# A change to a kernel

A Trainium2 kernel in raw Bass. Each change is traced through the code before it is run; then its result is given, and at the end why.

## The inputs

From the reference program:

~~~python
D_MODEL = 1024
BATCH = 1
SEQ = 256
DEPTH = 2
N_MIXERS = 2
MLA_HEADS = 8
MLA_Q_RANK = 384
MLA_KV_RANK = 256
MLA_NOPE_DIM = 128
MLA_ROPE_DIM = 64
MLA_V_DIM = 128
ROPE_THETA = 10000.0
MOBA_HEADS = 8
MOBA_HEAD_DIM = D_MODEL // MOBA_HEADS
MOBA_BLOCK = 256
MOBA_TOP_K = 3
REL_BUCKETS = 32
REL_MAX_DISTANCE = 1024
D_FF = 4 * D_MODEL
Q_BLOCK = 128
RMS_EPS = 1e-6
N_MLA_LAYERS = (DEPTH + 1) // 2
N_MOBA_LAYERS = DEPTH // 2
DEPTH_2 = 1
GRID_W = 64
CTX_LEN = 256
EPS = 1e-6
NA_HEADS = 8
HEAD_DIM = 64
NA_WIDTH = NA_HEADS * HEAD_DIM
NA_ROWS = 8
NA_COLS = 16
SSD_HEADS = 8
SSD_HEAD_DIM = 64
SSD_WIDTH = SSD_HEADS * SSD_HEAD_DIM
SSD_GROUPS = 2
SSD_STATE = 128
SSD_CONV = 3
SSD_CHUNK = 128
GN = SSD_GROUPS * SSD_STATE
XBC_WIDTH = SSD_WIDTH + 2 * GN
MIX_WIDTH = NA_WIDTH + SSD_WIDTH
IN_WIDTH = 3 * NA_WIDTH + SSD_WIDTH + XBC_WIDTH + 2 * SSD_HEADS
D_FF_2 = 2816
FFN_CONV = 3
_drawn_inputs = setup_inputs
def setup_inputs(seed=0):
    out = dict(first_inputs(seed))
    for name, value in second_inputs(seed + 1).items():
        if name != "x":
            out[name + "_2"] = value
    return out
def setup_inputs(seed=0):
    import zlib
    import numpy as np
    out = dict(_drawn_inputs(seed))
    spreads = {}
    factors = {'mla_q_a_norm': 5.154,
     'mla_kv_a_norm': 3.461,
     'mla_q_nope_norm': 5.835,
     'mla_q_rope_norm': 8.0,
     'mla_k_nope_norm': 7.248,
     'mla_k_rope_norm': 8.0,
     'moba_q_norm': 8.0,
     'moba_k_norm': 8.0,
     'ctx_2': 5.284,
     'ada_b_2': 4.563,
     'norm1_w_2': 3.671,
     'rpb_2': 8.0,
     'ssd_conv_b_2': 57.518,
     'a_log_2': 3.469,
     'ssd_d_2': 64.0,
     'ssd_norm_w_2': 5.502,
     'norm2_w_2': 3.37,
     'ffn_conv_b_2': 35.345}
    for name, (base, spread) in spreads.items():
        noise = np.random.default_rng([zlib.crc32(name.encode()), seed]).standard_normal(out[name].shape)
        drawn = base * np.exp(spread * noise) if base else spread * noise
        out[name] = __import__('jax').numpy.asarray(drawn.astype(out[name].dtype))
    for name, factor in factors.items():
        out[name] = (out[name] * factor).astype(out[name].dtype)
    return out
~~~

## The kernel

This version passes the check below. Parts that the changes do not touch are left out, as marked.

~~~python
import math
from contextlib import ExitStack
import numpy as np
import concourse.bass as bass
from concourse import mybir
F32 = mybir.dt.float32
F32R = mybir.dt.float32r
I32 = mybir.dt.int32
ALU = mybir.AluOpType
ACT = mybir.ActivationFunctionType
AX = mybir.AxisListType
P = 128
T = 256
D = 1024
KD = D // P
# ... lines 16 to 34 left out
    at, out = 0, {}
# ... lines 36 to 41 left out
GEMMS = [("mla_in", 4, 4, 2), ("mla_uq", 4, 8, 1), ("mla_ukv", 2, 8, 1), ("mla_o", 4, 4, 2), ("mlp0", 32, 16, 1),
         ("qkv", 12, 12, 2), ("moba_o", 4, 4, 2), ("mlp1", 32, 16, 1),
         ("v", 2, 4, 2), ("dt", 1, 1, 1), ("xs", 2, 4, 1), ("bc", 2, 4, 1), ("q", 2, 2, 2), ("k", 2, 6, 1), ("z", 2, 2, 2),
         ("out", 4, 4, 2), ("glu", 22, 22, 1)]
def alternate(steps):
    seq = [(0, 0), (0, 1), (1, 0)]
    for s in range(1, steps):
        seq += [(0, s + 1)] if s + 1 < steps else []
        seq.append((1, s))
    return seq
SMALL = [("t5a", 6), ("h0", 4), ("t5b", 18), ("cT", 3), ("kpe", 1), ("qn", 4), ("qp", 2), ("kn", 4), ("att0", 24), ("m0", 4), ("d0", 4),
# ... lines 53 to 58 stand in the diff
        small[name] = at
        at += n
    chunk, unit, down = 0, 0, 0
    first_chunk, first_unit, released = {}, {}, []
    for name, n, units, group in GEMMS:
        first_chunk[name], first_unit[name] = chunk, unit
# ... lines 65 to 71 stand in the diff
                else:
                    released.append(("small", small[MLPS[name]] + 4))
        else:
            per = units * group // n
            for j in range(n):
                if (j + 1) % group:
                    down += 1
                    released.append(("down", down))
                else:
                    released.append(("gemm", unit + per * (j // group + 1)))
        chunk += n
        unit += units
        if name == "mlp0":
# ... lines 85 to 91 stand in the diff
            unit += 6
    return first_chunk, first_unit, released, small
MLPS = {"mlp0": "d0", "mlp1": "d1"}
GC, GU, RELEASED, SU = plan()
ROOTS = [(0, 2), (2, 8), (8, 40), (40, 48), (48, 56), (0, 2), (0, 2), (8, 40), (0, 2), (0, 2), (0, 2), (0, 2), (0, 2), (0, 2)]
HI0 = dict(h0=0, cT=4, m0=7, h1=11, m1=15, hc=19, hx=23, yT=27, m2=29)
LO = dict(h0=4, m0=8, h1=28, m1=32, hc=52, hx=56, m2=60)
# ... lines 99 to 105 stand in the diff
        seq.append(("P", h))
        if h + 3 < H:
            seq.append(("S", h + 3))
        seq.append(("O", h))
    return seq, {x: n for n, x in enumerate(seq)}
def window_order():
# ... lines 112 to 119 left out
    units, n = {}, 0
# ... lines 121 to 129 left out
def program(nc, weights, x_in, ctx_in, cols_in, rows_in, consts_in, select_in, pos_col_in, t5_pos_in, t5_cols_in, rpb_in, gates_dram,
            final_dram, t5_dram, out):
    with ExitStack() as stack:
# ... lines 133 to 138 left out
        acts = sbuf("acts", [P, 2, 2, 2048], F32R)
        x = sbuf("x", [P, 2, D])
        work = sbuf("work", [P, 6144])
        bias = sbuf("bias", [P, 4096])
# ... lines 143 to 147 left out
        stat = sbuf("stat", [P, 384])
        half = sbuf("half", [P, 48])
# ... lines 150 to 155 left out
        adac = sbuf("adac", [P, 80])
# ... lines 157 to 174 left out
        att = work[:, 0:4096]
        xn = view(work, 4096, 2, D)
# ... lines 177 to 192 left out
        ctx = view(work, 0, 2, D)
# ... lines 194 to 241 left out
        act_hi, act_lo = sem("activation_hi_ready"), sem("activation_lo_ready")
# ... lines 243 to 246 left out
        gemm_free = [sem(f"gemm_free{i}") for i in range(4)]
        small_ready = sem("small_ready")
        small_free = [sem(f"small_free{i}") for i in range(4)]
        dve_step, pool_step = sem("dve_step"), sem("pool_step")
        normed = sem("rows_normed")
        x_normed = [sem(f"x_normed{t}") for t in range(2)]
# ... lines 253 to 268 left out
        def gbank(u):
            return ps[u % 4]
        def sbank(u):
            return ps[4 + u % 4]
        def gemm_out(eng, u, i=None):
            eng.wait_ge(gemm_ready, u + 1 if i is None else 4 * i + (u + 1))
        def gemm_gone(eng, u):
            eng.wait_ge(gemm_free[u % 4], u // 4 + 1)
        def small_out(eng, u):
            eng.wait_ge(small_ready, u + 1)
        def small_gone(eng, u):
            eng.wait_ge(small_free[u % 4], u // 4 + 1)
# ... lines 281 to 283 left out
            def step(self, ins):
                ins.then_inc(self.sem, 1)
                self.n += 1
            def settle(self):
                self.eng.wait_ge(self.sem, self.n + self.turn)
# ... lines 289 to 295 left out
        def released(eng, c, i=None, per=0):
            kind, value = RELEASED[c]
            semaphore = {"gemm": gemm_ready, "down": down_used, "small": small_ready}[kind]
            eng.wait_ge(semaphore, value if i is None else per * i + value)
# ... lines 300 to 302 left out
                if 0 <= j < n:
                    return weights[name].shape[2]
        CHUNKS = GC["glu"] + KF2
        def quarters_of(n):
# ... lines 307 to 312 stand in the diff
        @block.sync
        def _(sp):
            sp.dma_start(x[:, :, :], x_in).then_inc(x_in_sb, 16)
            def load(name, j, i=None, pitch=0):
                c = GC[name] + j
                w, at = weights[name], j
                if c >= 2:
                    sp.wait_ge(lo_ready, c - 1 if i is None else pitch * i + (c - 1))
# ... lines 321 to 343 left out
            sp.wait_ge(gemm_ready, GU["mlp1"])
            sp.dma_start(ctx, ctx_in).then_inc(ctx_in_sb, 16)
            load_mlp("mlp1", 3, 3)
            sp.wait_ge(ada_used, 24)
            sp.dma_start(bias[:, :], rpb_in).then_inc(rpb_loaded, 16)
# ... lines 349 to 360 left out
            def load_down(step, i=None):
                if i is not None or step >= 2:
                    sp.wait_ge(down_lo, step - 1 if i is None else 4 * i + (step - 1))
# ... lines 364 to 366 left out
            sp.wait_ge(normed, 5)
# ... lines 368 to 381 left out
            for t in range(2):
                sp.wait_ge(out_ready, t + 1)
                sp.dma_start(out[:, t, :], xn[:, t, :]).then_inc(stored, 16)
            sp.wait_ge(stored, 32)
        @block.gpsimd
        def _(pool):
            pool.memset(half[:, :], -0.5).then_inc(pool_step, 1)
            pool.wait_ge(pool_step, 1)
            def roots(first, last):
                for n in range(first, last):
                    a, b = ROOTS[n]
                    pool.wait_ge(means_ready, n + 1)
                    pool.tensor_tensor(stat[:, a:b], stat[:, a:b], half[:, 0:b - a], ALU.pow).then_inc(roots_ready, 1)
# ... lines 395 to 398 left out
            pool.wait_ge(act_lo, LO["m0"])
# ... lines 400 to 402 left out
            for n in range(8):
# ... lines 404 to 409 left out
                for m, (dst, a, b) in enumerate(sums):
                    if m > 1:
                        pool.wait_ge(pool_step, CTX0 + 7 * (n // 2) + 3 * (n % 2) + m)
                    pool.tensor_tensor(dst, a, b, ALU.add).then_inc(pool_step, 1)
# ... lines 414 to 426 left out
        def _(pe):
            def small_start(u):
                if u >= 4:
                    pe.wait_ge(small_free[u % 4], u // 4)
            def gemm_start(u, i=None):
                if u >= 4:
                    pe.wait_ge(gemm_free[u % 4], u // 4 if i is None else i + u // 4)
            def weights_in(c, i=None, pitch=0):
                pe.wait_ge(lo_ready, c + 1 if i is None else pitch * i + (c + 1))
# ... lines 436 to 441 left out
            def flip(u, pieces, large=False):
                (gemm_start if large else small_start)(u)
                for at, src in pieces:
# ... lines 445 to 459 stand in the diff
                flip(SU[name] + n, [(P * f, x[:, t, (4 * half + f) * P:(4 * half + f + 1) * P]) for f in range(4)])
            def rows_units(c, u, kts, width, piece, lhs, group=1, i=None, pitch=0, between=None):
                pieces = range(0, width, piece)
# ... lines 463 to 491 left out
            def rows_of(which, kts=0):
                return [lambda k, t=t: act_pair(which, kts + k, t * P, P) for t in range(2)]
            def cols_unit(c, u, feats, which, i=None, pitch=0, start_=True):
                w = slot(c, KD, 256)
                gemm_start(u, i)
                for n, (f, wh) in enumerate(zip(feats, which)):
                    for k in range(KD):
# ... lines 499 to 511 stand in the diff
            def mlp(name, norm, steps, tiles, turns, after=None, then=None):
                c0, u0, d0 = GC[name], GU[name], SU[MLPS[name]]
                seq = alternate(steps)
                def up(n, s, i=None):
                    weights_in(c0 + n, i, 8)
# ... lines 517 to 523 stand in the diff
                    w = slot(c0 + n, tiles, D)
                    for half_ in range(2):
                        for t in range(2):
                            for k in range(tiles):
                                kt = (s % 2) * 2 + k
                                ins = product(sbank(d0 + 2 * half_ + t)[:, :], act_pair(1, kt, t * P, P),
                                              tuple(p[:, k, 512 * half_:512 * half_ + 512] for p in w),
                                              i is None and s == 0 and k == 0,
# ... lines 532 to 581 left out
            pe.wait_ge(act_lo, LO["h0"])
# ... lines 583 to 641 left out
            pe.wait_ge(act_lo, LO["h1"] - 2)
            with pe.Fori(0, 3) as i:
                for j in range(2):
                    rows_units(GC["qkv"] + 2 * j, GU["qkv"] + 2 * j, 4, 512, 512, rows_of(0), 2, i, 4,
                               between=lambda: pe.wait_ge(act_lo, LO["h1"]))
# ... lines 647 to 656 left out
                    .then_inc(small_ready, 1)
            causal_attention("att1", scores1, lambda t, h: qkv[:, t, 2 * D + h * P:2 * D + (h + 1) * P], H)
            for h in range(H):
                small_gone(pe, SU["att1"] + unit_c[("O", h)])
# ... lines 661 to 672 stand in the diff
                    n = GU["v"] + t + (0 if which else 2)
                    if c == 0:
                        gemm_start(n)
                    for k in range(4):
                        ins = product(gbank(n)[:, :], act_pair(which, 4 * (1 - c) + k, t * P, P),
                                      tuple(p[:, k, :] for p in slot(GC["v"] + c, 4, 512)),
                                      c == 0 and k == 0, c == 1 and k == 3)
                    if c:
                        ins.then_inc(gemm_ready, 1)
                if c == 0 and not which:
                    ins.then_inc(down_used, 1)
# ... lines 684 to 690 stand in the diff
            pe.wait_ge(act_lo, LO["hx"])
            values(0, 0)
            values(1, 0)
            both = rows_of(0) + rows_of(1)
# ... lines 695 to 697 left out
            w = slot(c, KD, 16)
# ... lines 699 to 850 left out
            pe.wait_ge(normed, 5)
            for n in range(2):
                flip(SU["yT"] + n, [(T * a + P * t, yrow[:, t, (2 * n + a) * P:(2 * n + a + 1) * P])
                                    for a in range(2) for t in range(2)])
            for p in range(4):
                gemm_gone(pe, GU["na_o"] + p)
# ... lines 857 to 867 stand in the diff
                pe.wait_ge(down_lo, s + 1 if i is None else 4 * i + (s + 1))
                at = 2 * (s % 2)
                for half_ in range(2):
                    for t in range(2):
                        ins = product(sbank(d0 + 2 * half_ + t)[:, :], act_pair(1, at, t * P, P),
                                      tuple(split_down[:, p, 512 * half_:512 * half_ + 512] for p in range(2)),
                                      i is None and s == 0, i is None and s == KF2 - 1)
                        if i is None and s == KF2 - 1:
# ... lines 876 to 889 left out
        def _(act):
# ... lines 891 to 896 left out
            def copy(out_, in_, scale=None):
                if scale is None:
                    return act.activation(out_, in_, ACT.Copy)
                return act.activation(out_, in_, ACT.Copy, scale=scale)
            def split_hi(c, i=None, pitch=0):
                loads = 16 * (c // 2 + 1)
                act.wait_ge(w_loaded[c % 2], loads if i is None else 8 * pitch * i + loads)
                n = chunk_width(c)
                copy(split[:, c % 2, 0, 0:n], raw[:, c % 2, 0:n]).then_inc(hi_ready, 1)
            def used(c, i=None, pitch=0):
                per = {"gemm": 4, "down": pitch // 2}.get(RELEASED[c][0], 0)
                released(act, c, i, per)
                if c + 2 < CHUNKS:
                    split_hi(c + 2, i, pitch)
            def empty(u, dst, n=512, scale=None, a=0):
                gemm_out(act, u)
                src = gbank(u)[:, a:a + n]
                copy(dst, src, scale).then_inc(gemm_free[u % 4], 1)
            def small_empty(u, dst, n=512, scale=None):
                small_out(act, u)
                copy(dst, sbank(u)[:, 0:n], scale).then_inc(small_free[u % 4], 1)
# ... lines 918 to 921 left out
            def pair_empty(u, dst, scale=None):
                small_out(act, u)
                copy(dst, halves(u), scale).then_inc(small_free[u % 4], 1)
            def cols_hi(name, which=0, ns=range(4)):
                for n in ns:
                    k, t = place(name, n)
                    if which:
                        gemm_gone(act, GU[name] + n)
# ... lines 930 to 935 stand in the diff
                        (small_gone if small else gemm_gone)(act, units + n)
                    else:
                        act.wait_ge(x_added, gated + n + 1)
                    t, a = n % 2, 512 * (n // 2)
                    act.activation(xn[:, t, a:a + 512], x[:, t, a:a + 512], ACT.Square,
                                   accum_out=stat[:, 72 + n:73 + n]).then_inc(x_sq, 1)
            def norm_second_tile(root):
                act.wait_ge(roots_ready, root)
                copy(xn[:, 1, :], x[:, 1, :], stat[:, 1:2]).then_inc(x_normed[1], 1)
# ... lines 945 to 958 left out
            def mlp(name, steps, turns, hidden, beside=None, peel=0):
                c0, seq = GC[name], alternate(steps)
# ... lines 961 to 973 left out
            def t5_evict(b):
                for n in range(6):
# ... lines 976 to 979 left out
                    act.activation(t5_rows(b)[:, 512 * n:512 * (n + 1)], sbank(u)[0:32, :], ACT.Identity,
                                   bias=t5c[0:32, 65:66]).then_inc(small_free[u % 4], 1)
# ... lines 982 to 1007 left out
            for n, fs in enumerate((2, 2, 1)):
# ... lines 1009 to 1013 left out
                ins.then_inc(act_hi, 1)
# ... lines 1015 to 1017 left out
            for name, dst, each, per in (("mla_uq", q0, 192, 2), ("mla_ukv", kv, 256, 4)):
                for m in range(8):
# ... lines 1020 to 1029 left out
                    copy(dst[:, t, 2 * each * p:2 * each * (p + 1)], gbank(u)[:, 0:2 * each])\
                        .then_inc(gemm_free[u % 4], 1)
# ... lines 1032 to 1041 left out
            def causal_attention(name, count):
                def probabilities(h):
                    b = h % 2
                    act.wait_ge(max_ready, count + h + 1)
                    for tile, a, n in ((1, 0, 256), (0, 256, 128)):
                        ins = act.activation(att[:, 1024 + 512 * b + a:1024 + 512 * b + a + n],
                                             att[:, 512 * b + a:512 * b + a + n], ACT.Exp,
                                             bias=stat[:, 56 + 2 * b + tile:57 + 2 * b + tile],
# ... lines 1050 to 1054 left out
                def head_out(h):
                    u = SU[name] + unit_c[("O", h)]
                    small_out(act, u)
                    copy(acts[:, 1, 0, h * T:(h + 1) * T], sbank(u)[:, 0:T]).then_inc(out_hi, 1)
# ... lines 1059 to 1065 left out
            for g in range(4):
                act.dma_start(bias[32 * g:32 * g + 32, 0:3072].rearrange("p (h c) -> p h c", h=H),
                              t5_dram[8 * g:8 * g + 8, :].rearrange("h (r c) -> r h c", c=384))\
                    .then_inc(t5_bias_in, 16)
            causal_attention("att0", 0)
            def all_used(name, n):
                for j in range(n):
# ... lines 1073 to 1079 stand in the diff
                    if name == "mlp0":
                        act.activation(hi, relu_t[:, s % 2, :], ACT.Square).then_inc(hidden_hi, 1)
                        return
                    act.activation(square_t[:, s % 2, :], relu_t[:, s % 2, :], ACT.Square).then_inc(squared, 1)
                    act.wait_ge(squared, s + 1 if i is None else 4 * i + (s + 1))
                    copy(hi, square_t[:, s % 2, :]).then_inc(hidden_hi, 1)
                mlp(name, 16, 3, hidden, beside, peel)
# ... lines 1087 to 1106 left out
            c0, u0 = GC["qkv"], GU["qkv"]
            with act.Fori(0, 2) as i:
                for j in range(4):
                    used(c0 + j, i, 4)
                    for m in range(j - 1, j + 1) if j % 2 else ():
# ... lines 1112 to 1114 left out
                        act.activation(att[:, 512 * (m % 2):512 * (m % 2) + 512], gbank(u)[:, :], ACT.Square,
                                       scale=stat[:, m % 2:m % 2 + 1]).then_inc(sq_ready, 1)
                        copy(qkv[:, m % 2, bass.ds(i * 1024 + 512 * (m // 2), 512)], gbank(u)[:, :],
                             stat[:, m % 2:m % 2 + 1])\
                            .then_inc(gemm_free[u % 4], 1)
            for j in range(4):
                used(c0 + 8 + j)
                for m in range(j - 1, j + 1) if j % 2 else ():
                    empty(u0 + 8 + m, qkv[:, m % 2, 2048 + 512 * (m // 2):2560 + 512 * (m // 2)],
                          scale=stat[:, m % 2:m % 2 + 1])
            for n in range(4):
                pair_empty(SU["q1"] + n, pair(q1T, n), col("moba_q"))
            for n in range(4):
# ... lines 1128 to 1147 stand in the diff
            conv_units = [(GU["xs"] + f, xsT[:, f, :], 512) for f in range(4)] \
                + [(GU["bc"] + g, BT[:, g, :], 512) for g in range(2)] \
                + [(GU["bc"] + 2 + g, CT[:, g, :], 256) for g in range(2)]
            def softplus():
                act.wait_ge(sp_abs, 1)
                act.activation(tmp(2), tmp(1), ACT.Exp, scale=-1.0).then_inc(sp_exp, 1)
# ... lines 1154 to 1157 left out
            for j in range(4):
# ... lines 1159 to 1161 left out
                for n in (2 * j, 2 * j + 1):
                    u, y, m = conv_units[n]
                    gemm_out(act, u)
                    act.activation(y, gbank(u)[:, 0:m], ACT.Identity, scale=col("conv_w", 3 * n + 1, 1),
                                   bias=col("conv_b", n, 1)).then_inc(conv_mid, 1)
# ... lines 1167 to 1171 left out
            for j in range(2):
# ... lines 1173 to 1175 left out
                copy(nkT[:, 2 * j:2 * j + 2, T:2 * T], gbank(u)[:, :].rearrange("p (a b) -> p a b", a=2))\
                    .then_inc(gemm_free[u % 4], 1)
            all_used("z", 2)
            for t in range(2):
                u = GU["z"] + t
                gemm_out(act, u)
                act.activation(sz[:, t, :], gbank(u)[:, :], ACT.Silu).then_inc(gemm_free[u % 4], 1)
# ... lines 1183 to 1186 left out
            act.activation(tmp(7), sbank(u)[:, 0:64], ACT.Exp).then_inc(small_free[u % 4], 1)
# ... lines 1188 to 1196 left out
            def pair_out(p):
                gemm_out(act, GU["na_o"] + p)
                copy(acts[:, 1, 0, p * T:(p + 1) * T], gbank(GU["na_o"] + p)[:, 0:T]).then_inc(out_hi, 1)
            for i in range(2 * H + 1):
                if i < 2 * H:
                    u = SU["na"] + unit_w[("S", i)]
                    act.wait_ge(max_ready, 2 * H + i + 1)
                    act.activation(att[:, 1024 + 512 * (i % 2):1536 + 512 * (i % 2)], sbank(u)[:, :], ACT.Exp,
                                   bias=stat[:, 56 + i % 2:57 + i % 2], accum_out=stat[:, 60 + i % 2:61 + i % 2])\
                        .then_inc(small_free[u % 4], 1)
                if i:
# ... lines 1208 to 1210 left out
                    copy(view(att, 2048 + 1024 * (h % 2), 4, T)[:, :, t * P:(t + 1) * P], halves(u, 4, P))\
                        .then_inc(small_free[u % 4], 1)
# ... lines 1213 to 1218 left out
            for n in range(2):
                u = SU["yT"] + n
                small_out(act, u)
                for a in range(2):
                    k = 4 + 2 * n + a
                    ins = copy(acts[:, 1, 0, k * T:(k + 1) * T], sbank(u)[:, T * a:T * (a + 1)],
                               col("ssd_norm", 2 * n + a, 1))
# ... lines 1226 to 1232 stand in the diff
                w = cols[:, bass.ds(12 * k + (CA["fconv_w"] + 3 * s + 1), 1)]
                bb = cols[:, bass.ds(4 * k + (CA["fconv_b"] + s), 1)]
                released(act, GC["glu"] + s, i, 4)
                act.activation(gact[:, b, :], gbank(u)[:, 0:T], ACT.Identity, scale=w, bias=bb).then_inc(glu_mid, 1)
                if s + 2 < KF2:
                    split_hi(GC["glu"] + s + 2, i, 4)
                act.wait_ge(glu_taps, 4 * k + (s + 1))
                act.activation(gact[:, b, :], gact[:, b, :], ACT.Silu).then_inc(glu_act, 1)
                act.wait_ge(gemm_free[u % 4], u // 4 + 1 + k)
                copy(acts[:, 1, 0, 512 * b:512 * b + T], prod_t[:, b, :]).then_inc(hidden_hi, 1)
# ... lines 1243 to 1245 left out
                copy(split_down[:, 0, :], raw_down[:, b, :]).then_inc(down_hi, 1)
# ... lines 1247 to 1254 left out
        def _(v):
# ... lines 1256 to 1274 left out
            def norm_rows(src, dst, junk):
# ... lines 1276 to 1279 left out
                for t in range(2):
                    v.tensor_scalar(dst[:, t, :], src[:, t, :], stat[:, t:t + 1], None, ALU.mult).then_inc(normed, 1)
            def means_of_x(norm):
                v.wait_ge(x_sq, 4 * norm)
# ... lines 1284 to 1293 stand in the diff
                step(v.tensor_tensor(stat[:, 4:6], stat[:, 0:2], stat[:, 0:2], ALU.mult))
                settle()
            def norm_x(norm):
                sum_squares_of_x(norm)
                v.tensor_scalar(xn[:, 0, :], x[:, 0, :], stat[:, 0:1], None, ALU.mult).then_inc(x_normed[0], 1)
            def split_lo(c, i=None, pitch=0):
                v.wait_ge(hi_ready, c + 1 if i is None else pitch * i + (c + 1))
                n = chunk_width(c)
                v.tensor_tensor(split[:, c % 2, 1, 0:n], raw[:, c % 2, 0:n], split[:, c % 2, 0, 0:n].bitcast(F32),
                                ALU.subtract).then_inc(lo_ready, 1)
            def used(c, i=None, pitch=0):
                if c + 2 < CHUNKS:
                    split_lo(c + 2, i, pitch)
# ... lines 1307 to 1309 left out
            def cols_scale(name, n, gain, shift=None, large=False):
                u, (k, _) = (GU if large else SU)[name] + n, place(name, n)
                free = (gemm_free if large else small_free)[u % 4]
                dst = quarters_of(n)
                (gemm_out if large else small_out)(v, u)
                src = (gbank if large else sbank)(u)[:, :].rearrange("p (a b) -> p a b", a=4)
                g = spread(gain[:, k:k + 4], 1, P)
                if shift is None:
                    v.tensor_tensor(dst, src, g, ALU.mult).then_inc(free, 1)
                else:
                    step(v.tensor_tensor(dst, src, g, ALU.mult))
                    settle()
                    v.tensor_tensor(dst, dst, spread(shift[:, k:k + 4], 1, P), ALU.add).then_inc(free, 1)
            def cols_lo(name, n, which=0):
                k, t = place(name, n)
                v.wait_ge(act_hi, HI0[name] + n + 1)
                v.tensor_tensor(tokens_of(which, 1, k, t), quarters_of(n), tokens_of(which, 0, k, t).bitcast(F32),
                                ALU.subtract).then_inc(act_lo, 1)
                if n == 3:
                    v.wait_ge(act_lo, LO[name])
            def cols_out(name, gain, shift=None):
                for n in range(5):
                    if n < 4:
# ... lines 1333 to 1338 stand in the diff
                for a in range(tiles):
                    at = (k0 + a) * T
                    ins = v.scalar_tensor_tensor(acts[:, 1, 1, at:at + T], sbank(u)[:, a * T:(a + 1) * T],
                                                 gain[:, a:a + 1], acts[:, 1, 0, at:at + T].bitcast(F32),
                                                 ALU.mult, ALU.subtract)
                    if a < tiles - 1:
                        step(ins)
                ins.then_inc(small_free[u % 4], 1)
            def add_scaled(u, n):
                half, t = n // 2, n % 2
                dst = x[:, t, 512 * half:512 * (half + 1)]
                small_out(v, u)
                v.scalar_tensor_tensor(dst, sbank(u)[:, :], stat[:, 4 + t:5 + t], dst, ALU.mult, ALU.add)\
                    .then_inc(small_free[u % 4], 1)
            def add_units(units, ns, small=False, gate=None):
                free, bank = (small_free, sbank) if small else (gemm_free, gbank)
                for n in ns:
                    u, half, t = units + n, n // 2, n % 2
                    dst = x[:, t, 512 * half:512 * (half + 1)]
                    (small_out if small else gemm_out)(v, u)
                    if gate is None:
                        v.tensor_tensor(dst, bank(u)[:, :], dst, ALU.add).then_inc(free[u % 4], 1)
# ... lines 1361 to 1366 left out
                if gate is not None:
                    for n in ns:
                        half, t = n // 2, n % 2
                        dst = x[:, t, 512 * half:512 * (half + 1)]
                        v.tensor_tensor(dst, dst, att[:, 512 * n:512 * (n + 1)], ALU.add).then_inc(x_added, 1)
                    v.wait_ge(x_added, 4 * gate + max(ns) + 1)
# ... lines 1373 to 1394 left out
            def mlp(name, steps, turns, per, hidden, beside=None, peel=0, after=None):
                c0, seq = GC[name], alternate(steps)
# ... lines 1397 to 1453 left out
            for bits in (3, 14, 34):
                part_ = math.floor(rest * 2 ** (bits + 2)) / 2 ** (bits + 2) if bits < 34 else rest
# ... lines 1456 to 1604 left out
            def square_relu(name):
                def hidden(s, i=None):
                    u, b = GU[name] + s, s % 2
                    if name == "mlp0":
                        v.wait_ge(gemm_free[u % 4], u // 4 + 1 if i is None else i + (u // 4 + 1))
                        step(v.tensor_tensor(square_t[:, b, :], relu_t[:, b, :], relu_t[:, b, :], ALU.mult))
                        settle()
                    v.wait_ge(hidden_hi, HID0[name] + s + 1 if i is None else 4 * i + (HID0[name] + s + 1))
                    v.tensor_tensor(acts[:, 1, 1, 512 * b:512 * b + 512], square_t[:, b, :],
                                    acts[:, 1, 0, 512 * b:512 * b + 512].bitcast(F32), ALU.subtract)\
                        .then_inc(act_lo, 1)
                return hidden
# ... lines 1617 to 1641 left out
            def gate_out(u, g):
                gemm_out(v, u)
                dst = gates[:, g // 2, 512 * (g % 2):512 * (g % 2) + 512]
                v.tensor_tensor(dst, gbank(u)[:, :], dst, ALU.add).then_inc(gemm_free[u % 4], 1)
            def modulation(layer, n):
# ... lines 1647 to 1650 left out
                if layer == 0:
                    step(v.tensor_tensor(adac[:, 0:16], gbank(u)[:, 0:16], col("ada_cols", 0, 16), ALU.add))
                    v.tensor_tensor(adac[:, 32:48], gbank(u)[:, 16:32], col("ada_cols", 0, 16), ALU.add)\
                        .then_inc(gemm_free[u % 4], 1)
                else:
                    v.tensor_tensor(adac[:, 16:32], gbank(u)[:, 0:16], col("ada_cols", 16, 16), ALU.add)\
                        .then_inc(gemm_free[u % 4], 1)
# ... lines 1658 to 1669 left out
            gain = col("attn_norm", 8, 8)
# ... lines 1671 to 1683 left out
            with v.Fori(0, 2) as i:
                for j in range(4):
                    used(GC["qkv"] + j, i, 4)
                    for m in range(j - 1, j + 1) if j % 2 else ():
                        v.wait_ge(sq_ready, 4 * i + (17 + m))
                        sq = att[:, 512 * (m % 2):512 * (m % 2) + 512].rearrange("p (a b) -> p a b", a=4)
                        v.tensor_reduce(stat[:, bass.ds(8 * i + (8 + 16 * (m % 2) + 4 * (m // 2)), 4)], sq, AX.X,
                                        ALU.add).then_inc(sq_used, 1)
# ... lines 1692 to 1705 left out
            v.wait_ge(t5_bias_in, 64)
            causal_attention("att1", 1.0 / math.sqrt(P), lambda h: bias[:, 384 * h:384 * h + 384], H)
            project_and_cols("moba_o", "m1", col("mlp_norm", 8, 8))
            means_of_x(3)
# ... lines 1710 to 1740 stand in the diff
            used(GC["dt"])
            u = GU["dt"]
            gemm_out(v, u)
            v.tensor_copy(cum, gbank(u)[0:16, :]).then_inc(gemm_free[u % 4], 1)
            conv_units = [(GU["xs"] + f, xsT[:, f, :], 2) for f in range(4)] \
                + [(GU["bc"] + g, BT[:, g, :], 2) for g in range(2)] + [(GU["bc"] + 2 + g, CT[:, g, :], 1) for g in range(2)]
            def outer_taps(n):
# ... lines 1748 to 1756 left out
                v.scalar_tensor_tensor(y[:, :, 0:T - 1], src[:, :, 1:T], col("conv_w", 3 * n + 2, 1), y[:, :, 0:T - 1],
                                       ALU.mult, ALU.add).then_inc(gemm_free[u % 4], 1)
# ... lines 1759 to 1762 left out
            v.tensor_tensor(z_.rearrange("p (a b) -> p a b", a=4), sbank(u)[:, 0:64].rearrange("p (a b) -> p a b", a=4),
                            spread(row("dt_bias"), 0, 4), ALU.add).then_inc(small_free[u % 4], 1)
# ... lines 1765 to 1767 left out
            v.tensor_scalar(uz, ez, 1.0, None, ALU.add).then_inc(sp_u, 1)
# ... lines 1769 to 1789 left out
            for n, (u, t, at, heads_) in enumerate(rotated):
# ... lines 1791 to 1797 left out
                for k, (a, r) in enumerate(((0, 0), (1, 1), (1, 0), (0, 1))):
                    ins = v.tensor_tensor(tm[k], src[:, :, 32 * a:32 * a + 32],
                                          spread(grid[:, 64 * t + 32 * r:64 * t + 32 * r + 32], 0, heads_), ALU.mult)
                    if k == 3:
                        ins.then_inc(gemm_free[u % 4], 1)
# ... lines 1803 to 1817 left out
            v.tensor_copy(cum, sbank(u)[0:16, :]).then_inc(small_free[u % 4], 1)
            u = SU["cumcol"]
            small_out(v, u)
            v.tensor_copy(stat[:, 256:320], sbank(u)[:, 0:64]).then_inc(small_free[u % 4], 1)
# ... lines 1822 to 1864 left out
            def pair_lo(p):
                u = GU["na_o"] + p
                v.wait_ge(out_hi, 2 * H + p + 1)
                v.tensor_tensor(acts[:, 1, 1, p * T:(p + 1) * T], gbank(u)[:, 0:T],
                                acts[:, 1, 0, p * T:(p + 1) * T].bitcast(F32), ALU.subtract)\
                    .then_inc(gemm_free[u % 4], 1)
# ... lines 1871 to 1879 left out
            def decay(h):
# ... lines 1881 to 1884 left out
                for n, (a, e, src, t) in enumerate(parts):
# ... lines 1886 to 1888 left out
                    if n == 3:
                        ins.then_inc(small_free[u % 4], 1)
# ... lines 1891 to 1920 left out
            for t in range(2):
                u = GU["y"] + t
                gemm_out(v, u)
                v.tensor_tensor(yrow[:, t, :], gbank(u)[:, :], yrow[:, t, :], ALU.add).then_inc(gemm_free[u % 4], 1)
                gemm_gone(v, u)
                for d in range(2):
# ... lines 1927 to 1930 left out
                    v.tensor_tensor(heads(tm), heads(sbank(u)[:, :]), spread(stat[:, c:c + 8], 1, 64), ALU.mult)\
                        .then_inc(small_free[u % 4], 1)
# ... lines 1933 to 1941 left out
            for t in range(2):
                ins = v.tensor_scalar(yrow[:, t, :], yrow[:, t, :], stat[:, t:t + 1], None, ALU.mult)
                if t:
                    ins.then_inc(normed, 1)
                else:
                    step(ins)
            for n in range(2):
# ... lines 1949 to 1955 stand in the diff
                v.wait_ge(glu_mid, 4 * k + (s + 1))
                for tap in (0, 2):
                    w = cols[:, bass.ds(12 * k + (CA["fconv_w"] + 3 * s + tap), 1)]
                    y = gact[:, b, 1:T] if tap == 0 else gact[:, b, 0:T - 1]
                    src = gbank(u)[:, 0:T - 1] if tap == 0 else gbank(u)[:, 1:T]
                    if tap:
                        settle()
                    ins = v.scalar_tensor_tensor(y, src, w, y, ALU.mult, ALU.add)
# ... lines 1964 to 1970 left out
                v.tensor_tensor(prod_t[:, b, :], gbank(u)[:, T:2 * T], gact[:, b, :], ALU.mult)\
                    .then_inc(gemm_free[u % 4], 1)
                v.wait_ge(hidden_hi, 4 * k + (HID0["glu"] + s + 1))
                v.tensor_tensor(acts[:, 1, 1, 512 * b:512 * b + T], prod_t[:, b, :],
                                acts[:, 1, 0, 512 * b:512 * b + T].bitcast(F32), ALU.subtract).then_inc(act_lo, 1)
# ... lines 1976 to 2023 left out
def kernel(**inputs):
# ... lines 2025 to 2049 left out
    def tiles(a):
# ... lines 2051 to 2122 left out
~~~

## The check

Each version is built for the chip and then run in the instruction-level simulator with its race detector on. The run must end, and the outputs must be finite and agree with the reference within bounds. A version can fail by a data race, a semaphore race, a deadlock, NaN or inf, wrong values, a read of memory that it has not written, or a refusal by the build. The simulator fills memory that was never written with NaN and refuses most reads of bytes that still belong to an earlier tile. The race detector takes semaphore waits and drains, with what follows from them, as order. Queue order serves between TensorE's matmuls and transposes, except in the row-tile case below; on another engine it does not order a compute instruction's write after an earlier compute instruction's read, whatever the distance. It also counts as data races, when nothing orders them, two engines on one PSUM bank and 32-partition quadrant, reads included; two matmuls from different row tiles of one tiling mode into one bank and quadrant; and two Pool instructions in which different Q7 cores both read or both write the same 16 partitions, the cores being counted from each operand's start partition. A wait on an engine's compute instruction covers its earlier compute instructions. Most reads of SBUF or PSUM bytes last written under another tensor's name are refused, padding included.

## Change 1, to the kernel above

~~~diff
--- before.py
+++ after.py
@@ -53,6 +53,8 @@
          ("h1", 4), ("q1", 4), ("k1", 4), ("att1", 24), ("m1", 4), ("d1", 4), ("hx", 4), ("dtrow", 1),
          ("cum", 1), ("cumcol", 1), ("later", 1), ("xsrow", 5), ("state", 2), ("cb", 2),
          ("nq", 2), ("nk", 2), ("na", 32), ("seg", 8), ("yoff", 4), ("yT", 2), ("m2", 4), ("d2", 4)]
+def up_step(name, step):
+    return step + 4 if (name, step) == ("mlp1", 15) else step
 def plan():
     small, at = {}, 0
     for name, n in SMALL:
@@ -65,7 +67,7 @@
         if name in MLPS:
             for is_down, step in alternate(n // 2):
                 if not is_down:
-                    released.append(("gemm", unit + step + 1))
+                    released.append(("gemm", unit + up_step(name, step) + 1))
                 elif step < n // 2 - 1:
                     down += 1
                     released.append(("down", down))
@@ -85,7 +87,7 @@
             first_unit["ada0"] = unit
             unit += 3
         if name == "mlp1":
-            first_unit["ada1"], first_unit["hc"] = unit, unit + 3
+            first_unit["ada1"], first_unit["hc"] = unit + 4, unit - 1
             unit += 7
         if name == "z":
             first_unit["na_o"], first_unit["y"] = unit, unit + 4
@@ -99,7 +101,7 @@
 LO0 = dict(mlp0=8, mlp1=32, glu=60)
 HID0 = dict(mlp0=0, mlp1=16, glu=32)
 RAW = ("m0", "h1", "m1")
-HC_ORDER = (1, 3, 0, 2)
+HC_ORDER = (2, 3, 0, 1)
 def causal_order():
     seq = [("S", 0), ("S", 1), ("S", 2)]
     for h in range(H):
@@ -307,6 +309,10 @@
             return att[:, 2048 + 512 * n:2560 + 512 * n].rearrange("p (a b) -> p a b", a=4)
         def place(name, n):
             return (4 * (n // 2), n % 2) if name in RAW else (4 * (n % 2), n // 2)
+        def two_of(which, part_, n):
+            return acts[:, which, part_, 2 * n * T:(2 * n + 2) * T]
+        def value_of(n, a=0, m=2):
+            return att[:, 2048 + 512 * n + T * a:2048 + 512 * n + T * (a + m)]
         def tokens_of(which, part_, k, t):
             return acts[:, which, part_, :].rearrange("p (k n) -> p k n", n=T)[:, k:k + 4, t * P:(t + 1) * P]
         block = stack.enter_context(nc.Block())
@@ -445,15 +451,18 @@
                     k, m = src.shape[0], src.shape[1]
                     ins = pe.transpose((gbank if large else sbank)(u)[0:m, at:at + k], src, ident[0:k, 0:k])
                 ins.then_inc(gemm_ready if large else small_ready, 1)
-            def rows_to_cols(name, norm=0):
+            def rows_to_cols(name):
                 for t in range(2):
-                    if norm:
-                        pe.wait_ge(x_normed[t], norm)
-                    else:
-                        pe.wait_ge(normed, t + 1)
+                    pe.wait_ge(normed, t + 1)
                     for half in range(2):
                         flip(SU[name] + 2 * t + half,
                              [(P * f, xn[:, t, (4 * half + f) * P:(4 * half + f + 1) * P]) for f in range(4)])
+            def pairs_to_cols(name, norm):
+                for t in range(2):
+                    pe.wait_ge(x_normed[t], norm)
+                for n in range(4):
+                    flip(SU[name] + n, [(T * a + P * t, xn[:, t, (2 * n + a) * P:(2 * n + a + 1) * P])
+                                        for a in range(2) for t in range(2)])
             def flip_x(name, units, n, small=False):
                 half, t = n // 2, n % 2
                 (small_gone if small else gemm_gone)(pe, units + n)
@@ -499,13 +508,13 @@
                         ins = product(gbank(u)[:, n * T:(n + 1) * T], tuple(p[:, k, f * P:(f + 1) * P] for p in w),
                                       act_pair(wh, k, 0, T), k == 0, k == KD - 1)
                 ins.then_inc(gemm_ready, 1)
-            def first_up(c, u, name):
+            def first_up(c, u, name, tiles=4, units=2):
                 w = slot(c, KD, 256)
                 gemm_start(u)
-                for k0 in (0, 4):
-                    pe.wait_ge(act_lo, LO[name] - 2 + k0 // 2)
+                for k0 in range(0, KD, tiles):
+                    pe.wait_ge(act_lo, LO[name] - 4 + units * (k0 // tiles + 1))
                     for n in range(2):
-                        for k in range(k0, k0 + 4):
+                        for k in range(k0, k0 + tiles):
                             ins = product(gbank(u)[:, n * T:(n + 1) * T], tuple(p[:, k, n * P:(n + 1) * P] for p in w),
                                           act_pair(0, k, 0, T), n == 0 and k == 0, n == 1 and k == KD - 1)
                 ins.then_inc(gemm_ready, 1)
@@ -517,7 +526,7 @@
                     if n == 0:
                         first_up(c0, u0, norm)
                     else:
-                        cols_unit(c0 + n, u0 + s, (0, 1), (0, 0), i)
+                        cols_unit(c0 + n, u0 + up_step(name, s), (0, 1), (0, 0), i)
                 def down(n, s, i=None):
                     weights_in(c0 + n, i, 8)
                     pe.wait_ge(act_lo, LO0[name] + s + 1 if i is None else 4 * i + (LO0[name] + s + 1))
@@ -661,12 +670,11 @@
             project_and_flip("moba_o", "m1")
             def modulation_and_context(n):
                 modulation(1, n)
-                if n == 30:
+                if n == 27:
                     pe.wait_ge(normed, 4)
-                    for t in range(2):
-                        for half in range(2):
-                            flip(GU["hc"] + 2 * t + half,
-                                 [(P * f, ctx[:, t, (4 * half + f) * P:(4 * half + f + 1) * P]) for f in range(4)], True)
+                    for m in range(4):
+                        flip(GU["hc"] + m, [(T * a + P * t, ctx[:, t, (2 * m + a) * P:(2 * m + a + 1) * P])
+                                            for a in range(2) for t in range(2)], True)
             mlp("mlp1", "m1", 16, 2, 3, modulation_and_context)
             def values(c, which):
                 for t in range(2):
@@ -684,7 +692,7 @@
             weights_in(GC["v"])
             pe.wait_ge(act_lo, LO["hc"] - 2)
             values(0, 1)
-            rows_to_cols("hx", 1)
+            pairs_to_cols("hx", 1)
             weights_in(GC["v"] + 1)
             pe.wait_ge(act_lo, LO["hc"])
             values(1, 1)
@@ -857,11 +865,13 @@
             for n in range(2):
                 small_gone(pe, SU["yT"] + n)
             rows_gemm("out", 4, 4, 512, 512, rows_of(1), 2)
-            rows_to_cols("m2", 2)
-            pe.wait_ge(act_lo, LO["m2"])
+            pairs_to_cols("m2", 2)
             d0 = SU["d2"]
             def up(s, i=None):
                 weights_in(GC["glu"] + s, i, 4)
+                if i is None and s == 0:
+                    first_up(GC["glu"], GU["glu"], "m2", 2, 1)
+                    return
                 cols_unit(GC["glu"] + s, GU["glu"] + s, (0, 1), (0, 0), i)
             def down(s, i=None):
                 pe.wait_ge(act_lo, LO0["glu"] + s + 1 if i is None else 4 * i + (LO0["glu"] + s + 1))
@@ -930,6 +940,22 @@
                     else:
                         small_gone(act, SU[name] + n)
                     copy(tokens_of(which, 0, k, t), quarters_of(n)).then_inc(act_hi, 1)
+            def two_hi(name, n, which=0):
+                (gemm_gone if which else small_gone)(act, (GU if which else SU)[name] + n)
+                copy(two_of(which, 0, n), value_of(n)).then_inc(act_hi, 1)
+            def two_values(name, n, gain, shift, which=0):
+                u = (GU if which else SU)[name] + n
+                (gemm_out if which else small_out)(act, u)
+                for a in range(2):
+                    f = 2 * n + a
+                    ins = act.activation(value_of(n, a, 1), (gbank if which else sbank)(u)[:, T * a:T * (a + 1)], ACT.Identity,
+                                         scale=gain[:, f:f + 1], bias=shift[:, f:f + 1])
+                ins.then_inc((gemm_free if which else small_free)[u % 4], 1)
+            def modulated_hi(name, gain, shift):
+                for n in range(4):
+                    if n % 2 == 0:
+                        two_values(name, n, gain, shift)
+                    two_hi(name, n)
             def x_squares(units, ns, small=False, gated=None):
                 for n in ns:
                     if gated is None:
@@ -1073,7 +1099,7 @@
                     used(GC[name] + j)
             def square_relu(name, beside=None, peel=0):
                 def hidden(s, i=None):
-                    u = GU[name] + s
+                    u = GU[name] + up_step(name, s)
                     act.activation(relu_t[:, s % 2, :], gbank(u)[:, :], ACT.Relu).then_inc(gemm_free[u % 4], 1)
                     act.wait_ge(gemm_free[u % 4], u // 4 + 1 if i is None else i + (u // 4 + 1))
                     hi = acts[:, 1, 0, 512 * (s % 2):512 * (s % 2) + 512]
@@ -1128,20 +1154,22 @@
                 pair_empty(SU["k1"] + n, pair(k1T, n), col("moba_k"))
             causal_attention("att1", H)
             project_and_cols("moba_o", "m1")
-            square_relu("mlp1")
-            def context_hi(ns):
-                for n in ns:
-                    gemm_gone(act, GU["hc"] + n)
-                    copy(tokens_of(1, 0, 4 * (n % 2), n // 2), quarters_of(n)).then_inc(act_hi, 1)
-            context_hi(HC_ORDER[:2])
-            x_squares(SU["d1"], range(3), True)
+            def context_values(n, i=None):
+                if i is None and n in (28, 30):
+                    ms = HC_ORDER[:2] if n == 28 else HC_ORDER[2:]
+                    for m in ms:
+                        two_values("hc", m, adac[:, 64:72], adac[:, 32:40], 1)
+                    for m in ms if n == 28 else ():
+                        two_hi("hc", m, 1)
+            square_relu("mlp1", context_values)
+            x_squares(SU["d1"], range(4), True)
+            for m in HC_ORDER[2:]:
+                two_hi("hc", m, 1)
+            norm_second_tile(11)
             used(GC["mlp1"] + 31)
-            x_squares(SU["d1"], (3,), True)
-            context_hi(HC_ORDER[2:])
-            norm_second_tile(11)
+            modulated_hi("hx", adac[:, 48:56], adac[:, 0:8])
             for t in range(2):
                 empty(GU["v"] + t, ncv[:, t, :])
-            cols_hi("hx")
             all_used("v", 2)
             for t in range(2):
                 empty(GU["v"] + 2 + t, nv[:, t, :])
@@ -1226,7 +1254,7 @@
                 ins.then_inc(act_hi, 1)
             project_to_x("out", 0)
             norm_second_tile(13)
-            cols_hi("m2")
+            modulated_hi("m2", adac[:, 56:64], adac[:, 16:24])
             used(GC["out"] + 3)
             def glu(s, i=None):
                 u, b, k = GU["glu"] + s, s % 2, 0 if i is None else i
@@ -1284,10 +1312,8 @@
                 step(v.tensor_tensor(stat[:, 0:2], stat[:, 72:74], stat[:, 74:76], ALU.add))
                 settle()
                 means_of(0, [(2, D)])
-            def sum_squares_of_x(norm, beside=None):
+            def sum_squares_of_x(norm):
                 means_of_x(norm)
-                if beside:
-                    beside()
                 v.wait_ge(roots_ready, len(roots))
             def squared_root(root):
                 v.wait_ge(roots_ready, root)
@@ -1333,6 +1359,25 @@
                         cols_scale(name, n, gain, shift)
                     if n:
                         cols_lo(name, n - 1)
+            def two_lo(hi, n, which=0):
+                v.wait_ge(act_hi, hi)
+                v.tensor_tensor(two_of(which, 1, n), value_of(n), two_of(which, 0, n).bitcast(F32), ALU.subtract)\
+                    .then_inc(act_lo, 1)
+            def modulated_lo(name, gain, shift):
+                for n in (1, 3):
+                    u = SU[name] + n
+                    small_out(v, u)
+                    for a in range(2):
+                        f = 2 * n + a
+                        ins = v.tensor_scalar(value_of(n, a, 1), sbank(u)[:, T * a:T * (a + 1)], gain[:, f:f + 1],
+                                              shift[:, f:f + 1], ALU.mult, ALU.add)
+                        if a == 0:
+                            step(ins)
+                    ins.then_inc(small_free[u % 4], 1)
+                    small_gone(v, u)
+                settle()
+                for n in range(4):
+                    two_lo(HI0[name] + n + 1, n)
             def scaled_lo(name, n, k0, tiles, gain, hi):
                 u = SU[name] + n
                 v.wait_ge(act_hi, hi)
@@ -1710,31 +1755,25 @@
             squared_root(9)
             v.wait_ge(ctx_in_sb, 16)
             norm_rows(ctx, ctx, xn)
-            def context_lo(ms):
-                for m in ms:
-                    n = HC_ORDER[m]
-                    v.wait_ge(act_hi, HI0["hc"] + m + 1)
-                    v.tensor_tensor(tokens_of(1, 1, 4 * (n % 2), n // 2), quarters_of(n),
-                                    tokens_of(1, 0, 4 * (n % 2), n // 2).bitcast(F32), ALU.subtract).then_inc(act_lo, 1)
             def modulation_and_context(n):
                 modulation(1, n)
                 if n == 30:
-                    for m in range(4):
-                        cols_scale("hc", m, adac[:, 64:72], adac[:, 32:40], True)
-                    context_lo((0, 1))
+                    for m in range(2):
+                        two_lo(HI0["hc"] + m + 1, HC_ORDER[m], 1)
             mlp("mlp1", 16, 3, 12, square_relu("mlp1"), lambda n, i=None: ada_half(1, n, i), after=modulation_and_context)
             for n in range(4):
                 add_scaled(SU["d1"] + n, n)
             for n in range(4):
                 small_gone(v, SU["d1"] + n)
-            sum_squares_of_x(4, lambda: used(GC["mlp1"] + 31))
-            v.tensor_scalar(xn[:, 0, :], x[:, 0, :], stat[:, 0:1], None, ALU.mult).then_inc(x_normed[0], 1)
-            context_lo((2, 3))
+            norm_x(4)
+            for m in (2, 3):
+                two_lo(HI0["hc"] + m + 1, HC_ORDER[m], 1)
             for layer in range(2):
                 for g in range(2):
                     gemm_gone(v, GU[f"ada{layer}"] + 1 + g)
-            v.wait_ge(act_lo, LO["hc"])
-            cols_out("hx", adac[:, 48:56], adac[:, 0:8])
+            used(GC["mlp1"] + 31)
+            modulated_lo("hx", adac[:, 48:56], adac[:, 0:8])
+            v.wait_ge(act_lo, LO["hx"])
             all_used("v", 2)
             z_, az, ez, uz, lz, se, mk = (tmp(k) for k in range(7))
             dt = stat[:, 96:160]
@@ -1949,7 +1988,8 @@
                 scaled_lo("yT", n, 4 + 2 * n, 2, col("ssd_norm", 2 * n, 2), HI0["yT"] + n + 1)
             project_to_x("out", 0)
             norm_x(5)
-            cols_out("m2", adac[:, 56:64], adac[:, 16:24])
+            modulated_lo("m2", adac[:, 56:64], adac[:, 16:24])
+            v.wait_ge(act_lo, LO["m2"])
             used(GC["out"] + 3)
             def glu(s, i=None):
                 u, b, k = GU["glu"] + s, s % 2, 0 if i is None else i
~~~

### Trace

1. The hunks, in the diff's order.
 - `up_step` moves mlp1's step 15 from unit u0+15 to u0+19 (u0 = `GU["mlp1"]`), and `plan` uses it in `released`.
 - `ada1` becomes u0+20..22 and `hc` u0+15..18. Before they were u0+16..18 and u0+19..22.
 - `HC_ORDER` becomes (2, 3, 0, 1).
 - `two_of` and `value_of` name `acts` spans of 512 columns and `att[2048+512n]`.
 - On PE, `pairs_to_cols` packs two feature tiles by 256 tokens per bank; `first_up` gets `tiles` and `units`; `up` uses `up_step`; the context flips move from n == 30 to n == 27; `hx` and `m2` use pairs; glu's first up uses `first_up`.
 - On ACT, `two_hi`, `two_values` and `modulated_hi` are added; `context_values` runs inside mlp1 at n = 28 and 30; the later hi copies are rearranged.
 - On Vector, `two_lo` and `modulated_lo` replace `cols_scale`, `context_lo` and `cols_out`.

2. Numbering. `alternate(16)` gives n=0 up 0, n=1 up 1, n=2 down 0, then up s at n = 2s-1 and down s at n = 2s+2, except the last, down 15, at n = 31. So n=27 is up 14, n=28 down 13, n=29 up 15, n=30 down 14 and n=31 down 15. After mlp1's 16 units `unit` is u0+16, so `unit - 1` is u0+15 for hc and `unit + 4` is u0+20 for ada1. With `unit += 7` the next GEMM starts at u0+23. The numbers u0..u0+22 are each used once.

3. Does `gemm_ready` still count in unit order? PE issues ups 0..14 (u0..u0+14), the four flips at n=27 (u0+15..18), and up 15 at n=29 (u0+19). The ada1 units were numbered after up 15 before the change and are after it again. The body of PE's `modulation` is left out; their order against n=29 rests on the old numbering.

4. `pairs_to_cols` layout. `T * a + P * t` for a, t in 0..1 covers columns 0, 128, 256 and 384 of one bank. Feature tile 2n+a lands at T*a, tokens t*128. `two_of(which, part, n)` starts at 2n*T, which is tile 2n at 256 tokens each, so the layout agrees with `act_pair(.., k, 0, T)`. The gain column f = 2n+a agrees too. Layout is sound.

5. `first_up` defaults. With tiles=4, units=2 the waits are LO-4+2 = LO-2 and LO, the old values. With 2 and 1 for m2 the waits are LO-3..LO, one per lo block in order n = 0..3. Each block carries two feature tiles. That agrees.

6. `modulated_lo` and `modulated_hi`. ACT produces values 0 and 2, Vector 1 and 3. ACT's `two_hi` on 1 and 3 waits through `small_gone`, which follows Vector's final increment; Vector's a == 0 write is earlier on the same engine, so that wait covers it. Vector's `two_lo` waits on `act_hi`, which covers ACT's values. ACT runs 0, 1, 2, 3, and its wait at 1 needs only the small unit from PE and Vector's preceding work, so no cycle appears here. `tensor_scalar` and Identity read PSUM with per-partition scalars from SBUF, which those engines accept.

7. Why hc is taken as 2, 3 first. `two_of(1, 0, 2)` starts at column 1024 and `two_of(1, 0, 3)` at 1536, clear of the hidden buffers at 0..1023 of `acts[:, 1]`. Blocks 0 and 1 would overwrite hidden data, so their hi copies stay after mlp1. `context_values` places even the bank evacuation of 0 and 1 at n == 30.

8. Can the PSUM banks sustain this? There are four GEMM banks, `ps[u % 4]`. At n=27 PE runs `flip(GU["hc"] + m, ..., True)` for m = 0..3, and `gemm_start` waits for units u0+11..14 to be freed. u0+14 is up 14, freed by the Relu of `hidden(14)`. That Relu belongs to ACT's n=27 and needs nothing later from PE. So the flips complete, and u0+15..18 occupy all four banks.

9. Then PE reaches n=29: `cols_unit(c0 + n, u0 + up_step(name, s), ...)` with unit u0+19. Its `gemm_start` is `pe.wait_ge(gemm_free[u % 4], u // 4)`. The preceding occupant of that bank is u0+15, which is hc m=0, so the wait needs m=0 freed.

10. Who frees hc m=0? Only `two_values("hc", 0, ...)`, whose last activation increments `gemm_free`. The former Vector `cols_scale("hc", m, ..., True)` is removed. In `context_values`, n == 28 takes `HC_ORDER[:2]` = (2, 3), freeing u0+17 and u0+18. m = 0 and 1 come at n == 30.

11. What must ACT pass between n=28 and n=30? At n=29 it handles up 15. `hidden` reads `gbank(u)` with no `gemm_out`, so its readiness wait has to be the one in `used(c0 + 29)`, through `released(act, c, ...)`. `RELEASED` for that chunk is now ("gemm", u0 + 19 + 1). ACT therefore waits until up 15 has completed. Up 15 waits for `gemm_free` of hc 0, and hc 0 is freed by ACT only after that wait. That closes a cycle of two engines.

12. Could another order escape it? ACT's `mlp` body is left out, so the exact place of `beside` within an n is unseen. Calling it before or after `used` at the same n makes no difference: n == 30 follows n = 29 either way. Only a call for n = 30 ahead of chunk 29's `used` would avoid the cycle, and no printed line suggests one. Vector's two context lo steps only wait on `act_hi` and free no bank. The gains in `adac[:, 64:72]` are irrelevant to this wait.

13. Remaining places. `norm_x(4)` keeps the x_normed[0] increment, and ACT's `norm_second_tile(11)` gives the other one, so `pairs_to_cols("hx", 1)` is fed. ACT's context reads of `adac` are ordered through `normed` 4 and hc's `gemm_ready`, provided the values come from layer 0; the writer of columns 64:72 is left out.

14. Weighing. The layouts, counts and cross-engine waits of the new pair form close. The bank cycle at mlp1's n=29 holds on any schedule if ACT visits n in order: PE holds on hc 0's bank, and ACT holds on up 15 before it frees hc 0. Nothing earlier in the changed code is seen to fail, so a deadlock is the likely first failure. The left-out ACT `mlp` body is the residual doubt.

Verdict before the run: it deadlocks (chance of passing: 15 in 100).

### Result

The version deadlocked.

~~~text
DeadlockException: Deadlock detected!
simulate(): machine quiescent with 47 timeline(s) still parked — deadlock:
  core 0 I-2992: parked on SemWait { wait: SyncWait { sync_type: semaphore, id: 132, ant_name: Some("gemm_free2"), wait_mode: sem_ge_imm, wait_value: Some(19), wait_reg: None }, receive_overhead_ns: 29 }
  core 0 I-3009: parked on Devi
~~~

## Trying a fix

Steps 9 to 11 found it. `GU["mlp1"]` is 59, so up 15 is unit 78: `gemm_free2` at 19 awaits hc 0, unit 74. The message is cut after I-3009. The repair must evacuate hc 0 at n == 28; evacuating all four also serves ada1's banks.

~~~diff
--- before.py
+++ after.py
@@ -312,6 +312,7 @@
         def two_of(which, part_, n):
             return acts[:, which, part_, 2 * n * T:(2 * n + 2) * T]
-        def value_of(n, a=0, m=2):
-            return att[:, 2048 + 512 * n + T * a:2048 + 512 * n + T * (a + m)]
+        def value_of(n, a=0, m=2, which=0):
+            at = 2048 * (1 - which) + 512 * n + T * a
+            return att[:, at:at + T * m]
         def tokens_of(which, part_, k, t):
             return acts[:, which, part_, :].rearrange("p (k n) -> p k n", n=T)[:, k:k + 4, t * P:(t + 1) * P]
@@ -943,5 +944,5 @@
             def two_hi(name, n, which=0):
                 (gemm_gone if which else small_gone)(act, (GU if which else SU)[name] + n)
-                copy(two_of(which, 0, n), value_of(n)).then_inc(act_hi, 1)
+                copy(two_of(which, 0, n), value_of(n, which=which)).then_inc(act_hi, 1)
             def two_values(name, n, gain, shift, which=0):
                 u = (GU if which else SU)[name] + n
@@ -949,5 +950,5 @@
                 for a in range(2):
                     f = 2 * n + a
-                    ins = act.activation(value_of(n, a, 1), (gbank if which else sbank)(u)[:, T * a:T * (a + 1)], ACT.Identity,
+                    ins = act.activation(value_of(n, a, 1, which), (gbank if which else sbank)(u)[:, T * a:T * (a + 1)], ACT.Identity,
                                          scale=gain[:, f:f + 1], bias=shift[:, f:f + 1])
                 ins.then_inc((gemm_free if which else small_free)[u % 4], 1)
@@ -1156,9 +1157,8 @@
             project_and_cols("moba_o", "m1")
             def context_values(n, i=None):
-                if i is None and n in (28, 30):
-                    ms = HC_ORDER[:2] if n == 28 else HC_ORDER[2:]
-                    for m in ms:
+                if i is None and n == 28:
+                    for m in HC_ORDER:
                         two_values("hc", m, adac[:, 64:72], adac[:, 32:40], 1)
-                    for m in ms if n == 28 else ():
+                    for m in HC_ORDER[:2]:
                         two_hi("hc", m, 1)
             square_relu("mlp1", context_values)
@@ -1362,5 +1362,5 @@
             def two_lo(hi, n, which=0):
                 v.wait_ge(act_hi, hi)
-                v.tensor_tensor(two_of(which, 1, n), value_of(n), two_of(which, 0, n).bitcast(F32), ALU.subtract)\
+                v.tensor_tensor(two_of(which, 1, n), value_of(n, which=which), two_of(which, 0, n).bitcast(F32), ALU.subtract)\
                     .then_inc(act_lo, 1)
             def modulated_lo(name, gain, shift):
~~~

All four hc banks become free before ACT waits for up 15. Context values move to `att[:, 0:2048]`, where `ctx` is dead once its flips are done; order 2, 3, 0, 1 keeps each write behind the flips that read it. This also removes a hidden race: hx values would overwrite hc values 0 and 1 before Vector's unordered `two_lo` reads. Left-out ACT `mlp` code and later `att` users remain the risk. Chance of passing: 77 in 100.

The patched version passed the check.

The run confirms that the hang is gone and that the check finds no other failure in the patched version; that version was not run on a chip. The forecast's "must evacuate hc 0 at n == 28" is too strict: any release of hc 0 that does not lie behind ACT's wait for up 15 breaks the cycle. It cures the fault: all four context banks are emptied at `n == 28`. It gives up the split over 28 and 30. Moving context values to columns 0 to 2047 was not tested alone, so the hidden race named in the forecast rests on the code.

## Why change 1 failed

The rule comes from the code: a bank's next unit waits for the previous unit's release, so that release must not lie behind a wait for the next unit or for work that depends on it. In the starting kernel the context flips came at `n == 30`, after up 15, and Vector emptied them. A chip would hang too: engines meet only through semaphores, and the Trainium skill's debugging page names unsatisfiable waits as a cause of hangs.

The trace in hindsight. The verdict before the run was right. Steps 8 to 11 decided it. Step 14's "cross-engine waits of the new pair form close" is false: ACT's hx `two_values` writes `value_of(0)` while nothing printed orders it after Vector's `two_lo` of hc 0, which follows `x_normed[0]`. The removed Vector wait on `LO["hc"]` likewise left its own rewrite of `value_of(1)` without a printed wait. No run showed this race, since the deadlock came first; the patched version lacks it, because `value_of` puts the context values at columns 0 to 2047 and hx at 2048. Step 12's doubt about the left-out ACT `mlp` body is answered by the two runs together: the wait at 19 shows that hc 0 was not released, and with its release at `n == 28` the hang is gone. ACT's own wait is not in the printed part of the message. Steps 3 and 13 rested partly on left-out lines.

To carry over. When units are renumbered or flips are moved earlier into rotating banks, check for each unit that its predecessor in the same bank can be released without a wait for that unit or for anything that depends on it. When a staging buffer is shared by two phases, check that every read of the first phase is ordered before the write that replaces those bytes.
